# A change to a kernel

A Trainium2 kernel in raw Bass for eight cores. Each change is traced through the code before it is run; then its result is given, and at the end why.

## The inputs

From the reference program:

~~~python
D_MODEL = 1024
BATCH = 8
SEQ = 2048
DEPTH = 1
DEC_BATCH = 128
DEC_SEQ = 1
PAST_LEN = 16384
D_MIX = D_MODEL
D_RET = D_MIX // 2
D_LRU = D_MIX - D_RET
N_RET_HEADS = 4
RET_HEAD_DIM = D_RET // N_RET_HEADS
N_LRU_BLOCKS = 8
LRU_BLOCK = D_LRU // N_LRU_BLOCKS
CONV_LRU = 4
CONV_FFN = 3
D_FF = ((8 * D_MODEL // 3 + 127) // 128) * 128
CHUNK = 128
ROPE_BASE = 10000.0
LRU_C = 8.0
EPS = 1e-6
N_MOD = 6
D_PROJ = 4 * D_RET + 2 * D_LRU
def setup_inputs(seed: int = 0) -> dict:
    key = jax.random.key(seed)
    ks = jax.random.split(key, 40)
    f32 = jnp.float32
    nrm = lambda k, shape, s: jax.random.normal(k, shape, f32) * s
    L = DEPTH
    u = jax.random.uniform(ks[20], (L, D_LRU), f32, 0.9, 0.999)
    sa = u ** (1.0 / LRU_C)
    lam = jnp.log(sa) - jnp.log1p(-sa)
    return {
        "x_prompt": nrm(ks[0], (BATCH, SEQ, D_MODEL), 1.0),
        "x_sample": nrm(ks[1], (DEC_BATCH, DEC_SEQ, D_MODEL), 1.0),
        "c_prompt": nrm(ks[2], (BATCH, D_MODEL), 1.0),
        "c_sample": nrm(ks[3], (DEC_BATCH, D_MODEL), 1.0),
        "state_ret": nrm(ks[4], (L, DEC_BATCH, N_RET_HEADS, RET_HEAD_DIM, RET_HEAD_DIM), 0.5),
        "state_lru_h": nrm(ks[5], (L, DEC_BATCH, D_LRU), 0.5),
        "state_lru_conv": nrm(ks[6], (L, DEC_BATCH, CONV_LRU - 1, D_LRU), 1.0),
        "state_ffn_conv": nrm(ks[7], (L, DEC_BATCH, CONV_FFN - 1, D_FF), 1.0),
        "w_ada": nrm(ks[8], (L, D_MODEL, N_MOD * D_MODEL), 0.3 * D_MODEL ** -0.5),
        "b_ada": nrm(ks[9], (L, N_MOD * D_MODEL), 0.02),
        "g_mix": 1.0 + nrm(ks[10], (L, D_MODEL), 0.02),
        "w_in": nrm(ks[11], (L, D_MODEL, D_PROJ), D_MODEL ** -0.5),
        "conv_lru_w": nrm(ks[12], (L, CONV_LRU, D_LRU), CONV_LRU ** -0.5),
        "conv_lru_b": nrm(ks[13], (L, D_LRU), 0.02),
        "w_r": nrm(ks[14], (L, N_LRU_BLOCKS, LRU_BLOCK, LRU_BLOCK), LRU_BLOCK ** -0.5),
        "b_r": nrm(ks[15], (L, D_LRU), 0.02),
        "w_i": nrm(ks[16], (L, N_LRU_BLOCKS, LRU_BLOCK, LRU_BLOCK), LRU_BLOCK ** -0.5),
        "b_i": nrm(ks[17], (L, D_LRU), 0.02),
        "lam": lam,
        "w_out": nrm(ks[18], (L, D_MIX, D_MODEL), D_MIX ** -0.5),
        "g_ffn": 1.0 + nrm(ks[19], (L, D_MODEL), 0.02),
        "w_up_conv": nrm(ks[21], (L, D_MODEL, D_FF), D_MODEL ** -0.5),
        "w_up_gate": nrm(ks[22], (L, D_MODEL, D_FF), D_MODEL ** -0.5),
        "conv_ffn_w": nrm(ks[23], (L, CONV_FFN, D_FF), CONV_FFN ** -0.5),
        "conv_ffn_b": nrm(ks[24], (L, D_FF), 0.02),
        "w_down": nrm(ks[25], (L, D_FF, D_MODEL), D_FF ** -0.5),
        "g_final": 1.0 + nrm(ks[26], (D_MODEL,), 0.02),
    }
~~~

## The kernel

This version passes the check below. Parts that the changes do not touch are left out, as marked.

~~~python
import math
from contextlib import ExitStack
import numpy as np
import concourse.bass as bass
import concourse.mybir as mybir
from concourse.bass_utils import run_bass_kernel_spmd
F32 = mybir.dt.float32
BF16 = mybir.dt.bfloat16
AF = mybir.ActivationFunctionType
ALU = mybir.AluOpType
AX = mybir.AxisListType
D = 1024
# ... lines 13 to 17 left out
NT = 16
# ... lines 19 to 22 left out
def _consts():
# ... lines 24 to 31 left out
    cos = np.cos(ang).astype(np.float32).astype(np.float64)
    sin = np.sin(ang).astype(np.float32).astype(np.float64)
    log_g = np.log(1.0 - 2.0 ** (-5.0 - np.arange(4, dtype=np.float64)))
    inner = (np.arange(SEQ) % 512 + 1.0)[:, None]
    dec = np.concatenate([np.exp(inner * log_g[None, :]), (128.0 ** -0.5) * np.exp(-inner * log_g[None, :])], axis=1)
    tab = np.stack([dec[:, :, None] * cos[:, None, :], dec[:, :, None] * sin[:, None, :]], axis=1)
    c["rope"] = np.ascontiguousarray(tab.astype(np.float32))
    c["g512"] = [float(np.exp(512.0 * log_g[h])) for h in range(4)]
    c["g1"] = [float(np.exp(log_g[h])) for h in range(4)]
    angS = (np.float32(PAST_LEN) * inv_freq).astype(np.float32)
    cs = np.cos(angS).astype(np.float32)
    sn = np.sin(angS).astype(np.float32)
    sc = np.float32(128.0 ** -0.5)
    c["rotS"] = np.stack([cs, sn, cs * sc, sn * sc]).astype(np.float32)
    return c
CONST = _consts()
VFM = {}
_off = 0
for _n, _w in [("g_mix", 8), ("g_ffn", 8), ("g_fin", 8), ("clw", 16), ("clb", 4), ("b_r", 4), ("b_i", 4), ("lam", 4),
               ("cfw", 66), ("cfb", 22), ("b_ada", 48)]:
    VFM[_n] = (_off, _w)
    _off += _w
NVFM = _off
class Tick:
    def __init__(self, sem):
        self.sem = sem
        self.n = 0
    def __call__(self, inst):
        inst.then_inc(self.sem, 1)
        self.n += 1
        return self.n
class Fills:
    def __init__(self):
        self.n = {}
        self.place = {}
    def add(self, bank, *key):
        k = self.n.get(bank, 0)
        self.n[bank] = k + 1
        self.place[(bank,) + key] = k + 1
        return k
    def up(self, bank, *key):
        return self.place[(bank,) + key]
BANKS = ["01", "0", "1", "2", "3", "4", "5", "6", "7"]
# ... lines 75 to 81 stand in the diff
       "scan", "hc", "cat", "xci", "xcb", "bnd", "gsf", "xm"]
    + ["s_sq", "s_rs", "s_h", "s_xl", "s_qk", "s_xc", "s_qT", "s_qm", "s_krbf", "s_tg", "s_th", "s_la", "s_m", "s_hl", "s_vpe",
       "s_osum", "s_vg", "s_prod", "s_pow", "s_ret", "s_x1", "s_sq2", "s_rs2", "s_h2", "s_uc", "s_gl", "s_aT", "s_y", "s_sq3",
       "s_rs3", "s_yo"]
    + ["d_u%d" % k for k in range(6)] + ["d_u0%d" % c for c in range(4)] + ["d_u4%d" % c for c in range(4)] + ["d_dn0", "d_dn1", "d_gfin", "d_scf", "d_cfs", "d_rp", "d_ya0", "d_ya1", "d_xl0", "d_xl1", "d_xl2", "d_xl3", "yadd", "d_yp0", "d_yp1"]
    + ["u_init", "u_gelu", "u_bnd", "ysq", "yrs", "yo"]
)
def declare(nc):
    d = {}
    def din(name, shape):
        d[name] = nc.dram_tensor(name, list(shape), F32, kind="ExternalInput").ap()
    def dout(name, shape):
        d[name] = nc.dram_tensor(name, list(shape), F32, kind="ExternalOutput").ap()
    din("xp", [SEQ, D])
    din("xsT", [128, 8, NS])
    din("cT", [128, 8, 17])
    din("st_ret", [NS, 4, 128, 128])
    din("st_hT", [128, 4, NS])
    din("st_clT", [128, 4, 3, NS])
    din("st_cfT", [128, NFF, 2, NS])
    din("w_ada0", [128, 4, 4096])
    din("w_ada", [32, 128, 1024])
    din("w_in", [128, 6, 4096])
    din("w_out", [D, D])
    din("w_upc", [NFF, 128, 1024])
    din("w_upg", [NFF, 128, 1024])
    din("w_dn", [DFF, D])
    din("wr_bd", [128, 4, 128])
    din("wi_bd", [128, 4, 128])
    din("vfm", [128, NVFM])
    din("row_g_final", [D])
    for n in ["ident", "maskT", "rope", "rotS"]:
        din("c_" + n, CONST[n].shape)
    dout("yp", [SEQ, D])
    dout("ysT", [128, 8, NS])
    dout("o_retp", [4, 128, 128])
    dout("o_hpT", [128, 4])
    dout("o_clpT", [128, 4, 3])
    dout("o_cfpT", [128, NFF, 2])
    dout("o_rets", [NS, 4, 128, 128])
    dout("o_hsT", [128, 4, NS])
# ... lines 123 to 127 left out
def allocate(nc, es):
    B = {}
# ... lines 130 to 135 left out
    def at(off, name, shape, dt=F32):
        n = size[dt]
        for w in shape[1:]:
            n *= w
        off = (off + 31) // 32 * 32
        B[name] = nc.alloc_sbuf_tensor_at("sb_" + name, list(shape), dt, offset=off)
        return off + n
    o = base
    for name, shape, dt in [
        ("ident", [128, 128], F32), ("identb", [128, 128], BF16), ("ones", [128, 128], F32), ("vfm", [128, NVFM], F32),
        ("modT", [128, 6, 8, 17], F32), ("gsm", [128, 8], F32), ("gsf", [128, 8], F32), ("cf", [128, 4], F32),
# ... lines 147 to 152 left out
        ("s_hT", [128, 8, NS], BF16), ("xsT", [128, 8, NS], F32), ("s_sq", [128, 8, NS], F32), ("s_xn", [128, 8, NS], F32),
        ("s_ms", [128, NS], F32), ("s_rs", [128, NS], F32), ("s_x1", [128, 8, NS], F32), ("ucar", [128, NFF, 2], F32),
# ... lines 155 to 197 left out
        at(ht + i * 8192, "hT%d" % i, [128, 8, 512], BF16)
    at(ht + 8192, "wc3", [128, 4, 8, 128], BF16)
    m1 = ht + 16384
    at(m1, "m1", [128, 1024])
    at(m1 + 4096, "tab", [128, 2, 8, 64])
    at(m1, "wg3", [128, 4, 8, 128], BF16)
    rot = m1 + 8192
    for i in range(2):
        at(rot + 2048 * i, "rot%d" % i, [128, 1024], BF16)
        at(rot + 4096 + 2048 * i, "qkT%d" % i, [128, 8, 128], BF16)
        at(rot + 8192 + 4096 * i, "catl%d" % i, [128, 4, 512], BF16)
        at(rot + 20480 + 1024 * i, "v_bf%d" % i, [128, 512], BF16)
    for i in range(4):
        at(rot + 16384 + 1024 * i, "catr%d" % i, [128, 4, 128], BF16)
        at(rot + 4096 * i, "xe%d" % i, [128, D])
    at(rot, "aT", [128, NFF, 512], BF16)
    x1t = rot + 22528
    for i in range(2):
        at(x1t + 4096 * i, "x1t%d" % i, [128, D])
        at(x1t + 4096 * i, "yt%d" % i, [128, D])
    at(x1t, "wada1", [128, 8, 512], BF16)
    p = x1t
    for n, w in [("f_us", 1), ("f_gs", 1), ("f_cs", 2), ("f_uc", 1)]:
        p = at(p, n, [128, NFF, w * NS])
    at(p, "f_aT", [128, NFF, NS], BF16)
    gm = x1t + 8192
    at(gm, "gate_m", [128, D])
    at(gm, "gate_f", [128, D])
    xt = gm + 4096
    at(xt, "xt", [128, D])
    for name, off in [("xl0", xt), ("xl1", xt + 6144), ("xl2", xt + 10240), ("xl3", ht)]:
        at(off, name, [128, D])
    at(xt + 4096, "h", [128, D], BF16)
    at(xt + 6144, "gs_row", [128, D])
    at(xt + 10240, "sh_row", [128, D])
    st = xt + 14336
    at(st, "s_S", [128, 4, 4, 128])
    at(st, "s_tmp", [NS, 512])
    for i in range(4):
        at(st + 2048 + 1024 * i, "s_m%d" % i, [NS, 4, 64])
    at(st + 6144, "s_rot", [NS, 4, 64])
# ... lines 239 to 244 stand in the diff
    at(w0, "wada0", [128, 8, 512], BF16)
    at(w0, "s_vg", [NS, 4, 4, 128], BF16)
    at(w0 + 4096, "s_QM", [128, 4, 4, NS])
    at(w0 + 5120, "s_krbf", [NS, 512], BF16)
    at(w0 + 6144, "s_vbf", [NS, 512], BF16)
    at(w0 + 7168, "s_qT", [128, 4, NS])
    for i in range(2):
        at(w0 + 4096 * i, "xr%d" % (i + 2), [128, D])
    at(w0, "wc5", [128, 2, 8, 128], BF16)
    at(w0 + 4096, "wg5", [128, 2, 8, 128], BF16)
    m2 = w0 + 8192
    at(m2, "m2", [128, 1024])
    for i in range(2):
        at(m2 + 2048 * i, "ac%d" % (i + 1), [128, 512])
    at(m2, "junk", [128, D], BF16)
    at(m2 + 2048, "junk3", [128, D], BF16)
    at(xt, "s_c", [128, 8, 17])
    return B
def V(B, name):
    o, w = VFM[name]
    return B["vfm"][:, o:o + w]
def h4(ap):
    return ap.rearrange("p (h d) -> p h d", h=4)
def cols(i, w=128):
    return slice(i * w, (i + 1) * w)
def over(ap, n):
    return ap.unsqueeze(2).broadcast_to([ap.shape[0], ap.shape[1], n])
def xbuf(B, T):
    return B["xe%d" % T] if T < 4 else B["xt"]
def xsem(S, T):
    return S["d_xe%d" % T] if T < 4 else S["d_xt"]
def xloads(T):
    return 16 if T < 4 else 16 * (T - 3)
def norm_out(B, T):
    return B["hT%d" % ((T // 4) % 2)] if T < NT else B["hT0"]
LAST_BANKS = ["0", "1", "7"]
SQ_AT = [(8, 20), (5, 11), (5, 11)]
SCALE_AT = [(10, 22), (7, 13), (7, 13)]
def out_banks(T):
    if T < 11:
        return ("3", "2")
    n = 2 * (T - 11)
    return LAST_BANKS[n % 3], LAST_BANKS[(n + 1) % 3]
def sp_program(e, G, B, S, F):
    e.dma_start(out=B["s_c"][:], in_=G["cT"]).then_inc(S["d_c"], 16)
    e.dma_start(out=B["vfm"][:], in_=G["vfm"]).then_inc(S["d_vfm"], 16)
    e.dma_start(out=B["ident"][:], in_=G["c_ident"]).then_inc(S["d_ident"], 16)
    for T in range(4):
        e.dma_start(out=xbuf(B, T)[:], in_=G["xp"][cols(T), :]).then_inc(xsem(S, T), 16)
    e.dma_start(out=B["tab"][:], in_=G["c_rope"][cols(0)]).then_inc(S["d_tab"], 16)
    e.wait_ge(S["scT"], 1)
    sp_load_x(e, G, B, S, 4)
    e.dma_start(out=B["maskT"][:], in_=G["c_maskT"]).then_inc(S["d_mask"], 16)
    e.dma_start(out=B["xsT"][:], in_=G["xsT"]).then_inc(S["d_xs"], 16)
# ... lines 299 to 304 stand in the diff
    sp_ffn(e, G, B, S, F)
    e.wait_ge(S["d_out"], 16 * 3)
    e.wait_ge(S["d_outT"], 16 * 4)
    e.wait_ge(S["d_cfs"], 32)
    e.wait_ge(S["d_rp"], 16)
    e.wait_ge(S["d_So"], 64)
    e.wait_ge(S["d_yp0"], 16 * 8)
    e.wait_ge(S["d_yp1"], 16 * 9)
def sp_load_x(e, G, B, S, T):
    if T >= 5:
        e.wait_ge(S["hh"], T - 4)
    if T < NT:
        src = G["xp"][cols(T), :]
    else:
        t = T - NT
        if t < 12:
            e.wait_ge(S["d_x1st%d" % (t % 2)], 16 * (t // 2 + 1))
        else:
            e.wait_ge(S["d_x1r"], 64)
        src = G["x1_scr"][cols(t), :]
    e.dma_start(out=B["xt"][:], in_=src).then_inc(S["d_xt"], 16)
def sp_store_x1(e, G, B, S, T):
    e.wait_ge(S["d_acc%d" % (T % 2)], 16 * (T // 2 + 1))
    e.dma_start(out=G["x1_scr"][cols(T), :], in_=B["x1t%d" % (T % 2)][:]).then_inc(S["d_x1st%d" % (T % 2)], 16)
def sp_slot(e, G, B, S, F, tau):
    if tau >= 12:
        sp_store_S(e, G, B, S, F, tau - 12)
    if tau + 5 < NT + 4:
        sp_load_x(e, G, B, S, tau + 5)
    if tau == 11:
        e.wait_ge(S["s_prod"], 1)
        sp_load_S(e, G, B, S, 0)
# ... lines 337 to 344 stand in the diff
    if tau == 9:
        e.wait_ge(S["s_xl"], 1)
        e.wait_ge(S["d_sst"], 32)
        e.dma_start(out=G["o_clsT"][:, :, 0:2, :], in_=B["s_cl"][:, :, 1:3, :]).then_inc(S["d_outT"], 16)
        e.dma_start(out=G["o_clsT"][:, :, 2, :], in_=B["s_xl"][:]).then_inc(S["d_outT"], 16)
    if tau == 14:
        e.wait_ge(S["s_hl"], 1)
        e.dma_start(out=G["o_hsT"], in_=B["s_a"][:]).then_inc(S["d_outT"], 16)
def sp_tail(e, G, B, S, F):
    sp_load_x(e, G, B, S, NT + 4)
    e.wait_ge(S["hc"], 16)
    e.dma_start(out=G["o_hpT"], in_=B["hcar"][:]).then_inc(S["d_out"], 16)
    e.dma_start(out=G["o_clpT"], in_=B["xcar"][:]).then_inc(S["d_out"], 16)
    e.wait_ge(S["free7"], F.up("7", "kv", NT - 1))
    e.dma_start(out=G["o_retp"].rearrange("h k v -> k h v"), in_=h4(B["Z"][:, :])).then_inc(S["d_rp"], 16)
    sp_store_x1(e, G, B, S, 10)
    for T in range(12, 16):
        e.wait_ge(S["d_xr%d" % (T - 12)], 16)
        e.dma_start(out=G["x1_scr"][cols(T), :], in_=B["xr%d" % (T - 12)][:]).then_inc(S["d_x1r"], 16)
        if T == 13:
            sp_store_x1(e, G, B, S, 11)
def sp_store_S(e, G, B, S, F, g):
    e.wait_ge(S["free4"], F.up("4", "skv", g, 3))
    e.dma_start(out=G["o_rets"][4 * g:4 * g + 4].rearrange("b h k v -> k b h v"), in_=B["s_S"][:]).then_inc(S["d_So"], 16)
def sp_load_S(e, G, B, S, g):
    e.dma_start(out=B["s_S"][:], in_=G["st_ret"][4 * g:4 * g + 4].rearrange("b h k v -> k b h v")).then_inc(S["d_S"], 16)
def sp_ffn(e, G, B, S, F):
    for s in range(NST):
        if s >= 1:
            sp_store_y(e, G, B, S, 4 * s - 1)
        if s + 1 < NST:
            sp_load_x(e, G, B, S, NT + 4 * s + 5)
        if s == 0:
            sp_sample_ffn(e, G, B, S, F)
            e.wait_ge(S["full7"], F.up("7", "swo"))
            e.wait_ge(S["d_outT"], 16 * 3)
            e.dma_start(out=B["gfin"][:], in_=G["row_g_final"].partition_broadcast(128)).then_inc(S["d_gfin"], 16)
        if s + 1 < NST:
            sp_load_x(e, G, B, S, NT + 4 * s + 6)
            sp_load_x(e, G, B, S, NT + 4 * s + 7)
        if s + 2 < NST:
# ... lines 386 to 417 left out
def pe_program(e, B, S, F):
    e.wait_ge(S["scT"], 1)
    for hb in range(4):
        pe_ada(e, B, S, F, hb)
        if hb == 0:
            e.wait_ge(S["d_ident"], 16)
        if hb < 2:
            e.wait_ge(S["free5"], F.up("5", "ada", hb))
            pe_row(e, B, S, F, "23"[hb], ("sh", hb), hb, lambda k: B["modT"][:, 0, k, 16:17])
# ... lines 427 to 430 left out
    for T in range(4):
        pe_x(e, B, S, F, T)
    for tau in range(NT):
# ... lines 434 to 448 left out
def pe_ada(e, B, S, F, hb):
    w = B["wada%d" % ADA_BUF[hb]]
    e.wait_ge(S["d_w%d" % ADA_BUF[hb]], 16 * ADA_NTH[hb])
    pe_fill(e, S, F, "5", "ada", hb)
# ... lines 453 to 461 left out
def pe_x(e, B, S, F, T):
    if T < 4:
        e.wait_ge(S["h0"], T + 1)
# ... lines 465 to 477 left out
def pe_L1(e, B, S, F, i):
    s, c = divmod(i, 4)
    hT = B["hT%d" % (s % 2)]
    e.wait_ge(S["free5"], F.up("5", "x", 4 * s + 3))
# ... lines 482 to 496 left out
    T = tau
# ... lines 498 to 526 left out
def pe_qk(e, B, S, F, T):
    e.wait_ge(S["free5"], F.up("5", "x", T))
# ... lines 529 to 542 left out
def pe_o_kv(e, B, S, F, T):
# ... lines 544 to 554 left out
    for h in range(4):
        i = e.matmul(B["ps7"][:, cols(h)], B["rot%d" % a][:, cols(4 + h)], B["v_bf%d" % a][:, cols(h)],
# ... lines 557 to 577 left out
def pe_qkT(e, B, S, F, T):
    e.wait_ge(S["rot"], T + 1)
    pe_fill(e, S, F, "6", "qkT", T)
    pb = B["ps6"][:, :].bitcast(BF16)
    for h in range(8):
        i = e.transpose(pb[:, cols(h)], B["rot%d" % (T % 2)][:, cols(h)], B["identb"][:])
# ... lines 584 to 589 left out
def pe_bg(e, B, S, F, tau):
    if tau in ADA_SLOT:
# ... lines 592 to 596 left out
    if tau in (2, 3):
        e.wait_ge(S["free5"], F.up("5", "ada", 2 + tau))
        pe_row(e, B, S, F, "5", ("gm", tau - 2), tau - 2, lambda k: B["modT"][:, 2, k, 16:17])
    if 3 <= tau <= 6:
        j = tau - 3
        e.wait_ge(S["s_h"], 1)
# ... lines 603 to 625 left out
    if tau == 11:
        for half in range(2):
            e.wait_ge(S["free5"], F.up("5", "ada", 6 + half))
            pe_row(e, B, S, F, "5", ("fsh", half), half, lambda k: B["modT"][:, 3, k, 16:17])
        e.wait_ge(S["gsf"], 1)
        for half in range(2):
            pe_row(e, B, S, F, "5", ("fgs", half), half, lambda k: B["gsf"][:, k:k + 1])
# ... lines 633 to 661 left out
def pe_ffn(e, B, S, F):
    for s in range(NST):
        e.wait_ge(S["free5"], F.up("5", "x", NT + 4 * s + 3))
# ... lines 665 to 717 left out
def pe_ffn_bg(e, B, S, F, s, m):
    if (s, m) == (0, 15):
        for half in range(2):
            e.wait_ge(S["free5"], F.up("5", "ada", 10 + half))
            pe_row(e, B, S, F, "5", ("gf", half), half, lambda k: B["modT"][:, 5, k, 16:17])
# ... lines 723 to 761 left out
def act_program(e, B, S, F):
    c = Tick(S["act"])
    e.wait_ge(S["d_c"], 16)
    e.activation(B["scT"][:], B["s_c"][:], AF.Silu).then_inc(S["scT"], 1)
    e.wait_ge(S["d_vfm"], 16)
    n = c(e.activation(B["sp"][:], V(B, "lam"), AF.Exp, scale=-1.0))
    e.wait_ge(S["act"], n)
    e.activation(B["sp"][:], B["sp"][:], AF.Ln, bias=1.0).then_inc(S["sp"], 1)
    e.wait_ge(S["d_ident"], 16)
    e.activation(B["identb"][:], B["ident"][:], AF.Copy).then_inc(S["identb"], 1)
    for T in range(4):
        act_square(e, B, S, F, T, B["he%d" % T][:])
# ... lines 774 to 777 left out
    act_square(e, B, S, F, 4, B["h"][:])
    for T in range(4):
        act_x(e, B, S, F, T)
    e.wait_ge(S["d_xs"], 16)
    e.activation(B["s_sq"][:], B["xsT"][:], AF.Square).then_inc(S["s_sq"], 1)
    for tau in range(NT):
# ... lines 784 to 792 left out
def act_square(e, B, S, F, T, junk):
    e.wait_ge(xsem(S, T), xloads(T))
    if T >= 1:
        e.wait_ge(S["sq"], T)
    if T >= 4:
        e.wait_ge(S["rr"], T - 3)
    e.activation(junk, xbuf(B, T)[:], AF.Square, accum_out=B["ss"][:, T % 4:T % 4 + 1]).then_inc(S["sq"], 1)
def act_x(e, B, S, F, T):
    e.wait_ge(S["full5"], F.up("5", "x", T))
    e.activation(norm_out(B, T)[:, :, cols(T % 4)], B["ps5"][:, :].bitcast(BF16).rearrange("p (k t) -> p k t", k=8), AF.Copy
                 ).then_inc(S["free5"], 1)
def act_gates(e, B, S, F, i):
# ... lines 805 to 808 left out
    e.activation(B["u"][:], B["ps5"][:, :], AF.Tanh, bias=B["hb_r"][:, k:k + 1], scale=0.5).then_inc(S["free5"], 1)
    e.wait_ge(S["full6"], F.up("6", "L2", i))
    e.activation(B["ig"][:], B["ps6"][:, :], AF.Tanh, bias=B["hb_i"][:, k:k + 1], scale=0.5).then_inc(S["free6"], 1)
def act_decay(e, B, S, F, i, c):
    k = i % 4
    u = B["u"]
    e.wait_ge(S["free5"], F.up("5", "L2", i))
    n = c(e.activation(B["aa"][:], u[:], AF.Exp, scale=B["hcf"][:, k:k + 1], bias=B["hcf"][:, k:k + 1]))
    e.wait_ge(S["act"], n)
    n = c(e.activation(u[:], u[:], AF.Exp, scale=B["cf"][:, k:k + 1], bias=B["cf"][:, k:k + 1]))
    e.wait_ge(S["act"], n)
    e.activation(u[:], u[:], AF.Sqrt, scale=-0.25, bias=B["quarter"][:, 0:1]).then_inc(S["sqr"], 1)
def act_L1(e, B, S, F, i):
    k = i % 4
    if i >= 2:
        e.wait_ge(S["cat"], i - 1)
        e.wait_ge(S["hc"], i - 1)
    e.wait_ge(S["full2"], F.up("2", "L1", i))
    o = VFM["clw"][0] + k * 4 + 3
    e.activation(B["xc%d" % (i % 2)][:], B["ps2"][:, :], AF.Identity, scale=B["vfm"][:, o:o + 1],
                 bias=V(B, "clb")[:, k:k + 1]).then_inc(S["xci"], 1)
    e.wait_ge(S["full3"], F.up("3", "L1", i))
    e.activation(B["gl%d" % (i % 2)][:], B["ps3"][:, :], AF.Gelu_apprx_tanh).then_inc(S["free3"], 1)
def act_gn(e, B, S, F, T):
    e.wait_ge(S["rs"], T + 1)
    if T >= 1:
        e.wait_ge(S["ret"], T)
    for h in range(4):
        i = e.activation(B["gn"][:, cols(h)], B["ps4"][:, cols(h)], AF.Identity, scale=B["rs"][:, h:h + 1],
                         bias=B["nb"][:, h:h + 1])
    i.then_inc(S["free4"], 1)
def act_catr(e, B, S, F, T, bank):
    e.wait_ge(S["full" + bank], F.up(bank, "retT", T))
    if T >= 4:
        done = out_banks(T - 4)[1]
        e.wait_ge(S["full" + done], F.up(done, "O", T - 4))
    e.activation(B["catr%d" % (T % 4)][:].rearrange("p a b -> p (a b)"), B["ps" + bank][:, :].bitcast(BF16)[:, 0:512], AF.Copy
                 ).then_inc(S["free" + bank], 1)
def act_slot(e, B, S, F, tau, c):
    T = tau
    if tau >= 1:
        act_gates(e, B, S, F, tau - 1)
        act_decay(e, B, S, F, tau - 1, c)
    if T != 1:
        act_L1(e, B, S, F, T)
    e.wait_ge(S["full6"], F.up("6", "qkT", T))
    e.activation(B["qkT%d" % (T % 2)][:].rearrange("p a b -> p (a b)"), B["ps6"][:, :].bitcast(BF16), AF.Copy
                 ).then_inc(S["free6"], 1)
    if tau >= 1:
# ... lines 858 to 863 stand in the diff
    e.wait_ge(S["full1"], F.up("1", "vg", T))
# ... lines 865 to 871 stand in the diff
    act_bg(e, B, S, F, tau, c)
def act_bg(e, B, S, F, tau, c):
    if tau in (2, 3):
        act_row(e, B, S, F, "5", "gm", tau - 2, B["gate_m"])
    if 3 <= tau <= 6:
        j = tau - 3
        e.wait_ge(S["full5"], F.up("5", "sp", j))
        e.activation(B["s_proj"][:, cols(j, 512)], B["ps5"][0:NS, :], AF.Copy).then_inc(S["free5"], 1)
    if tau == 7:
        e.wait_ge(S["s_xl"], 1)
        e.activation(B["s_gl"][:].rearrange("p a b -> p (a b)"), B["ps5"][:, 4 * NS:8 * NS], AF.Gelu_apprx_tanh
                     ).then_inc(S["free5"], 1)
    if tau == 9:
        e.wait_ge(S["full5"], F.up("5", "ada", 11))
        e.wait_ge(S["s_qk"], 1)
        e.activation(B["s_krbf"][:], B["s_proj"][:, 512:1024], AF.Copy)
        e.activation(B["s_vbf"][:], B["s_proj"][:, 1024:1536], AF.Copy).then_inc(S["s_krbf"], 1)
        e.activation(B["s_tmp"][:], B["s_proj"][:, 1536:2048], AF.Tanh, scale=0.5).then_inc(S["s_tg"], 1)
    if tau == 10:
        e.wait_ge(S["free5"], F.up("5", "sg"))
        n = c(e.activation(B["s_g"][:], B["s_g"][:], AF.Tanh, scale=0.5))
        e.wait_ge(S["act"], n)
        e.activation(B["s_t"][:], B["s_g"][:, 0:4, :], AF.Copy).then_inc(S["s_th"], 1)
    if tau == 12:
        e.wait_ge(S["s_la"], 1)
        e.activation(B["s_a"][:], B["s_t"][:], AF.Exp)
        n = c(e.activation(B["s_m"][:], B["s_t"][:], AF.Exp, scale=2.0))
        e.wait_ge(S["act"], n)
        e.activation(B["s_m"][:], B["s_m"][:], AF.Sqrt, scale=-0.25, bias=B["quarter"][:, 0:1]).then_inc(S["s_m"], 1)
    if tau == 11:
        e.wait_ge(S["hs"], NT)
        e.wait_ge(S["hh"], NT - 4)
        for half in range(2):
            act_row(e, B, S, F, "5", "fsh", half, B["sh_row"])
        for half in range(2):
            act_row(e, B, S, F, "5", "fgs", half, B["gs_row"])
def act_ffn(e, B, S, F, c):
    cfw, cfb = VFM["cfw"][0], VFM["cfb"][0]
    for s in range(NST):
        for m in range(NFF + 1):
# ... lines 912 to 937 left out
            if s + 1 < NST and m in SQ_AT[s]:
                act_square(e, B, S, F, NT + 4 * s + 4 + SQ_AT[s].index(m), B["aT"][:, 20:22, :].rearrange("p a b -> p (a b)"))
            act_ffn_bg(e, B, S, F, s, m)
        e.wait_ge(S["free6"], F.up("6", "g", s, NFF - 1))
        if s + 1 < NST:
# ... lines 943 to 950 left out
            act_square(e, B, S, F, X + 2, B["junk"][:])
            act_x(e, B, S, F, X + 2)
            act_ysq(e, B, S, 4 * s, B["junk3"][:])
            act_square(e, B, S, F, X + 3, B["junk"][:])
# ... lines 955 to 989 left out
def dve_program(e, B, S, F):
# ... lines 991 to 994 left out
    e.tensor_scalar(B["hb_r"][:], V(B, "b_r"), 0.5, None, ALU.mult)
    e.tensor_scalar(B["hb_i"][:], V(B, "b_i"), 0.5, None, ALU.mult)
    for hb in range(4):
        dve_ada(e, B, S, F, hb)
        if hb >= 2:
            k = 4 * (hb - 2)
            e.wait_ge(S["free5"], F.up("5", "ada", hb))
            e.scalar_tensor_tensor(B["gsm"][:, k:k + 4], B["modT"][:, 1, k:k + 4, 16], 1.0, V(B, "g_mix")[:, k:k + 4], ALU.add,
                                   ALU.mult).then_inc(S["gsmh"], 1)
    for T in range(4):
        dve_scale(e, B, S, F, T)
        e.wait_ge(S["free3"], F.up("3", "sh", 1))
        e.wait_ge(S["hs"], T + 1)
        e.tensor_tensor(B["he%d" % T][:], xbuf(B, T)[:], B["sh_row"][:], ALU.add).then_inc(S["h0"], 1)
    for tau in range(NT):
        dve_slot(e, B, S, F, tau, c)
    dve_x1(e, B, S, F, 10, 1)
    dve_ret(e, B, S, F, NT - 2)
    dve_bn(e, B, S, F, NT - 1, c)
    dve_kv(e, B, S, F, NT - 1, c)
    dve_x1(e, B, S, F, 11, 0)
    dve_x1(e, B, S, F, 11, 1)
    dve_fin(e, B, S, F, NT - 1, c)
    dve_ffn(e, B, S, F, c)
def dve_ada(e, B, S, F, hb):
    e.wait_ge(S["full5"], F.up("5", "ada", hb))
    k = 4 * (hb % 2)
    e.tensor_tensor(B["modT"][:, hb // 2, k:k + 4, :], B["ps5"][:, 0:68].rearrange("p (c n) -> p c n", c=4),
                    over(V(B, "b_ada")[:, 4 * hb:4 * hb + 4], 17), ALU.add).then_inc(S["free5"], 1)
def dve_scale(e, B, S, F, T):
    if T == 0:
        e.wait_ge(S["free3"], F.up("3", "gs", 1))
    if T == NT:
        e.wait_ge(S["free5"], F.up("5", "fgs", 1))
    e.wait_ge(S["rr"], T + 1)
    x = xbuf(B, T)
    e.scalar_tensor_tensor(x[:], x[:], B["rstd"][:, T % 4:T % 4 + 1], B["gs_row"][:], ALU.mult, ALU.mult).then_inc(S["hs"], 1)
def dve_fin(e, B, S, F, i, c):
    s, k = divmod(i, 4)
    u, ig, xc = B["u"], B["ig"], B["xc%d" % (i % 2)]
    e.wait_ge(S["sqr"], i + 1)
    e.wait_ge(S["free2"], F.up("2", "L1", i))
    if s == 0:
        c(e.memset(u[:, 0:1], 0.5))
    n = c(e.scalar_tensor_tensor(ig[:], ig[:], 1.0, xc[:], ALU.add, ALU.mult))
    e.wait_ge(S["dve"], n)
    n = c(e.tensor_tensor(ig[:], ig[:], u[:], ALU.mult))
    e.wait_ge(S["xcb"], i + 1)
    e.wait_ge(S["dve"], n)
    init = 0.0 if s == 0 else B["hcar"][:, k:k + 1]
    e.tensor_tensor_scan(xc[:], B["aa"][:], ig[:], init, ALU.mult, ALU.add).then_inc(S["scan"], 1)
    e.wait_ge(S["scan"], i + 1)
# ... lines 1047 to 1059 stand in the diff
    e.wait_ge(S["free01"], F.up("01", "qk", T))
    e.tensor_tensor(B["rot%d" % (T % 2)][:], B["m1"][:], B["m2"][:], ALU.add).then_inc(S["rot"], 1)
def dve_kv(e, B, S, F, T, c):
    s, t = divmod(T, 4)
    sb = B["S_bf%d" % (T % 2)]
    Z = B["Z"]
    e.wait_ge(S["full7"], F.up("7", "kv", T))
    if t < 3:
        if s == 0:
            e.tensor_copy(sb[:], B["ps7"][:, :]).then_inc(S["free7"], 1)
        else:
            e.tensor_tensor(sb[:], B["ps7"][:, :], Z[:], ALU.add).then_inc(S["free7"], 1)
        return
    src = B["ps7"][:, :]
    if s > 0:
        e.wait_ge(S["free7"], F.up("7", "kv", T - 1))
        n = c(e.tensor_tensor(Z[:], src, Z[:], ALU.add))
        e.wait_ge(S["dve"], n)
        src = Z[:]
    for h in range(4):
        i = e.tensor_scalar(Z[:, cols(h)], src[:, cols(h)], CONST["g512"][h], None, ALU.mult)
    if T == NT - 1:
        i.then_inc(S["free7"], 1)
        return
    e.wait_ge(S["dve"], c(i))
    e.tensor_copy(sb[:], Z[:]).then_inc(S["free7"], 1)
def dve_bn(e, B, S, F, T, c):
    e.wait_ge(S["full4"], F.up("4", "o", T))
    if T >= 1:
        e.wait_ge(S["rs"], T)
    for h in range(4):
        i = e.bn_stats(B["stats"][:, h, :], B["ps4"][:, cols(h)])
    e.wait_ge(S["dve"], c(i))
    for h in range(4):
        i = e.bn_aggr(B["mv"][:, h, :], B["stats"][:, h, :])
    e.wait_ge(S["dve"], c(i))
    e.tensor_scalar(B["vpe"][:], B["mv"][:, :, 1], EPS, 4.0, ALU.add, ALU.mult).then_inc(S["rs_in"], 1)
def dve_conv(e, B, S, F, i, c):
    s, k = divmod(i, 4)
    xc = B["xc%d" % (i % 2)]
    e.wait_ge(S["xci"], i + 1)
    if s > 0:
        e.wait_ge(S["bnd"], i - 3)
        n = c(e.tensor_tensor(xc[:, 0:3], xc[:, 0:3], B["bnd"][:, k, :], ALU.add))
        e.wait_ge(S["dve"], n)
    for sh in (1, 2, 3):
        o = VFM["clw"][0] + k * 4 + 3 - sh
        n = c(e.scalar_tensor_tensor(xc[:, sh:512], B["ps2"][:, 0:512 - sh], B["vfm"][:, o:o + 1], xc[:, sh:512], ALU.mult,
                                     ALU.add))
        if sh < 3:
            e.wait_ge(S["dve"], n)
    e.tensor_copy(B["xcar"][:, k, :], B["ps2"][:, 509:512]).then_inc(S["free2"], 1)
def dve_x1(e, B, S, F, T, half):
    a = T % 2
    bank = out_banks(T)[half]
    e.wait_ge(S["full" + bank], F.up(bank, "O", T))
    if half == 0:
        if T == 0:
            e.wait_ge(S["free5"], F.up("5", "gm", 1))
            e.wait_ge(S["full5"], F.up("5", "ada", 8))
        elif T >= 2:
            e.wait_ge(S["d_x1st%d" % a], 16 * (T // 2))
    e.tensor_tensor(B["x1t%d" % a][:, cols(half, 512)], B["ps" + bank][:, :], B["gate_m"][:, cols(half, 512)], ALU.mult
                    ).then_inc(S["free" + bank], 1)
def dve_x1_last(e, B, S, F, T):
    if T == 12:
        e.wait_ge(S["d_So"], 64)
    for half, bank in enumerate(out_banks(T)):
        e.wait_ge(S["full" + bank], F.up(bank, "O", T))
        e.tensor_tensor(B["xr%d" % (T - 12)][:, cols(half, 512)], B["ps" + bank][:, :], B["gate_m"][:, cols(half, 512)], ALU.mult
                        ).then_inc(S["free" + bank], 1)
def dve_ret(e, B, S, F, t):
    e.wait_ge(S["free4"], F.up("4", "o", t))
    e.wait_ge(S["free1"], F.up("1", "vg", t))
# ... lines 1134 to 1148 stand in the diff
        dve_kv(e, B, S, F, tau - 1, c)
    if T != 1:
        dve_conv(e, B, S, F, T, c)
# ... lines 1152 to 1194 stand in the diff
        e.tensor_tensor(B["s_g"][:], B["ps5"][:, 0:8 * NS].rearrange("p (a b) -> p a b", a=8), over(B["vfm"][:, o:o + 8], NS),
# ... lines 1196 to 1201 stand in the diff
        e.wait_ge(S["dve"], n)
        n = c(e.tensor_tensor(B["s_tmp"][:], pr[:, 0:512], pr[:, 512:1024], ALU.mult))
        e.wait_ge(S["dve"], n)
        e.tensor_reduce(B["s_qk"][:], h4(B["s_tmp"][:, :]), AX.X, ALU.add).then_inc(S["s_prod"], 1)
    if tau == 11:
        pr = B["s_proj"]
        e.wait_ge(S["s_prod"], 1)
        e.wait_ge(S["s_th"], 1)
        n = c(e.scalar_tensor_tensor(B["s_t"][:], B["s_t"][:], 1.0, over(B["hcf"][:, :], NS), ALU.add, ALU.mult))
        e.wait_ge(S["dve"], n)
        e.scalar_tensor_tensor(B["s_g"][:, 4:8, :], B["s_g"][:, 4:8, :], 1.0, B["s_xc"][:], ALU.add, ALU.mult
                               ).then_inc(S["s_la"], 1)
        e.tensor_tensor(h4(pr[:, 0:512]), h4(pr[:, 1024:1536]), over(B["s_qk"][:, :], 128), ALU.mult).then_inc(S["s_osum"], 1)
    if tau == 13:
        ig = B["s_g"][:, 4:8, :]
        e.wait_ge(S["s_m"], 1)
        e.wait_ge(S["d_sst"], 32)
        e.wait_ge(S["s_la"], 1)
        c(e.tensor_tensor(ig, ig, B["s_m"][:], ALU.mult))
        n = c(e.tensor_tensor(B["s_a"][:], B["s_a"][:], B["s_h0"][:], ALU.mult))
        e.wait_ge(S["dve"], n)
        n = c(e.tensor_tensor(B["s_a"][:], B["s_a"][:], ig, ALU.add))
        e.wait_ge(S["dve"], n)
        e.tensor_tensor(B["s_catT"][:, 4:8, :], B["s_a"][:], B["s_gl"][:], ALU.mult).then_inc(S["s_hl"], 1)
def dve_s_group(e, B, S, F, g):
    st, osum = B["s_S"], B["s_proj"][:, 0:512]
    e.wait_ge(S["full5"], F.up("5", "so", g))
    e.wait_ge(S["s_osum"], g + 1)
    e.tensor_tensor(osum, B["ps5"][0:NS, :], osum, ALU.add).then_inc(S["free5"], 1)
    if g < 3:
        e.wait_ge(S["free5"], F.up("5", "so", g))
        e.nop().then_inc(S["s_osum"], 1)
    for h in range(4):
        bank = SKV_BANK[h]
        e.wait_ge(S["full" + bank], F.up(bank, "skv", g, h))
        e.scalar_tensor_tensor(st[:, :, h, :], st[:, :, h, :], CONST["g1"][h],
                               B["ps" + bank][:, :].rearrange("p (b v) -> p b v", b=4), ALU.mult, ALU.add
                               ).then_inc(S["free" + bank], 1)
def dve_s_norm(e, B, S, src, j, g, c):
    c(e.tensor_tensor(B["s_xn"][:], B[src][:], B["s_rs"][:, :].unsqueeze(1).broadcast_to([128, 8, NS]), ALU.mult))
    n = c(e.scalar_tensor_tensor(B["s_sq"][:], B["modT"][:, j + 1, :, 0:NS], 1.0, over(V(B, g), NS), ALU.add, ALU.mult))
    e.wait_ge(S["dve"], n)
    n = c(e.tensor_tensor(B["s_xn"][:], B["s_xn"][:], B["s_sq"][:], ALU.mult))
    e.wait_ge(S["dve"], n)
    return e.tensor_tensor(B["s_hT"][:], B["s_xn"][:], B["modT"][:, j, :, 0:NS], ALU.add)
def dve_s_rope(e, B, S, F, c):
    e.wait_ge(S["d_rot"], 16)
    e.wait_ge(S["free5"], F.up("5", "sp", 1))
    n = 0
    for j in range(2):
        x = h4(B["s_proj"][:, cols(j, 512)])
        cosb = B["s_rot"][:, 2 * j:2 * j + 1, :].broadcast_to([NS, 4, 64])
        sinb = B["s_rot"][:, 2 * j + 1:2 * j + 2, :].broadcast_to([NS, 4, 64])
        if n:
            e.wait_ge(S["dve"], n)
        e.tensor_tensor(B["s_m0"][:], x[:, :, 0:64], cosb, ALU.mult)
        e.tensor_tensor(B["s_m1"][:], x[:, :, 64:128], sinb, ALU.mult)
        e.tensor_tensor(B["s_m2"][:], x[:, :, 0:64], sinb, ALU.mult)
        n = c(e.tensor_tensor(B["s_m3"][:], x[:, :, 64:128], cosb, ALU.mult))
        e.wait_ge(S["dve"], n)
        e.tensor_tensor(x[:, :, 0:64], B["s_m0"][:], B["s_m1"][:], ALU.subtract)
        i = e.tensor_tensor(x[:, :, 64:128], B["s_m2"][:], B["s_m3"][:], ALU.add)
        if j == 0:
            n = c(i)
    i.then_inc(S["s_qk"], 1)
def dve_s_conv(e, B, S, c):
    w = V(B, "clw").rearrange("p (c k) -> p c k", k=4)
    e.wait_ge(S["d_sst"], 32)
    e.wait_ge(S["s_xl"], 1)
    n = c(e.tensor_tensor(B["s_xc"][:], B["s_xl"][:], over(w[:, :, 3], NS), ALU.mult))
    e.wait_ge(S["dve"], n)
    n = c(e.tensor_tensor(B["s_xc"][:], B["s_xc"][:], over(V(B, "clb"), NS), ALU.add))
    for k in range(3):
        c(e.tensor_tensor(B["s_a"][:], B["s_cl"][:, :, k, :], over(w[:, :, k], NS), ALU.mult))
        e.wait_ge(S["dve"], c.n)
        n = c(e.tensor_tensor(B["s_xc"][:], B["s_xc"][:], B["s_a"][:], ALU.add))
        e.wait_ge(S["dve"], n)
    e.tensor_copy(B["s_xcb"][:], B["s_xc"][:]).then_inc(S["s_xc"], 1)
def dve_ffn(e, B, S, F, c):
    cfw = VFM["cfw"][0]
    for s in range(NST):
        for m in range(NFF + 1):
# ... lines 1284 to 1311 left out
            if s + 1 < NST and m in SCALE_AT[s]:
                dve_scale(e, B, S, F, NT + 4 * s + 4 + SCALE_AT[s].index(m))
# ... lines 1314 to 1318 left out
        for t in range(4):
# ... lines 1320 to 1322 left out
            for cb in range(2):
# ... lines 1324 to 1329 left out
                if T == 0 and cb == 0:
                    e.wait_ge(S["free5"], F.up("5", "gf", 1))
# ... lines 1332 to 1340 left out
            if s + 1 < NST and t < 2:
                dve_scale(e, B, S, F, NT + 4 * s + 6 + t)
# ... lines 1343 to 1345 left out
def dve_s_up(e, B, S, F, c):
    w = V(B, "cfw").rearrange("p (m k) -> p m k", k=3)
# ... lines 1348 to 1358 left out
    e.tensor_tensor(uc[:], uc[:], over(V(B, "cfb"), NS), ALU.add).then_inc(S["s_uc"], 1)
# ... lines 1360 to 1362 left out
def dve_s_down(e, B, S, F):
    e.wait_ge(S["full7"], F.up("7", "sdn"))
    e.tensor_tensor(B["s_xn"][:], B["ps7"][:, 0:8 * NS].rearrange("p (a b) -> p a b", a=8), B["modT"][:, 5, :, 0:NS], ALU.mult
# ... lines 1366 to 1377 left out
def dve_ffn_bg(e, B, S, F, s, m, c):
    if (s, m) == (0, 2):
        osum = B["s_proj"][:, 0:512]
        e.wait_ge(S["free5"], F.up("5", "so", 3))
# ... lines 1382 to 1399 left out
    if (s, m) == (0, 11):
        e.wait_ge(S["full7"], F.up("7", "swo"))
        e.tensor_tensor(B["s_x1"][:], B["ps7"][:, 0:8 * NS].rearrange("p (a b) -> p a b", a=8), B["modT"][:, 2, :, 0:NS], ALU.mult
                        ).then_inc(S["free7"], 1)
        e.wait_ge(S["free7"], F.up("7", "swo"))
        e.tensor_tensor(B["s_x1"][:], B["s_x1"][:], B["xsT"][:], ALU.add).then_inc(S["s_x1"], 1)
# ... lines 1406 to 1408 left out
    if (s, m) == (0, 17):
        e.wait_ge(S["s_rs2"], 1)
        dve_s_norm(e, B, S, "s_x1", 3, "g_ffn", c).then_inc(S["s_h2"], 1)
# ... lines 1412 to 1414 left out
    if (s, m) == (1, 18):
        e.wait_ge(S["s_rs3"], 1)
        n = c(e.tensor_tensor(B["s_xn"][:], B["s_xn"][:], B["s_rs"][:, :].unsqueeze(1).broadcast_to([128, 8, NS]), ALU.mult))
        e.wait_ge(S["dve"], n)
        e.tensor_tensor(B["s_xn"][:], B["s_xn"][:], over(V(B, "g_fin"), NS), ALU.mult).then_inc(S["s_yo"], 1)
# ... lines 1420 to 1424 left out
    for T in range(4):
# ... lines 1426 to 1435 left out
    for T in range(4):
# ... lines 1437 to 1443 left out
    for tau in range(NT):
# ... lines 1445 to 1449 left out
def pool_load_ada(e, G, B, S, F, hb):
    if hb >= 4:
        e.wait_ge(S["full5"], F.up("5", "ada", ADA_BEFORE[hb]))
# ... lines 1453 to 1471 left out
    if tau in ADA_LOAD:
# ... lines 1473 to 1490 left out
def pool_tail(e, G, B, S, F, c):
# ... lines 1492 to 1496 left out
    e.wait_ge(S["rot"], NT)
# ... lines 1498 to 1502 left out
    for T in range(12, NT):
# ... lines 1504 to 1547 left out
def pool_bg(e, G, B, S, F, tau, c):
    if tau == 1:
        e.wait_ge(S["free5"], F.up("5", "ss1"))
        e.tensor_tensor(B["s_rs"][:], B["s_ms"][:], B["nhalf"][:], ALU.pow).then_inc(S["s_rs"], 1)
    if 10 <= tau <= 13:
        pool_s_masks(e, B, S, F, tau - 10, c)
def pool_s_masks(e, B, S, F, g, c):
    if g == 0:
        e.wait_ge(S["free5"], F.up("5", "sqT"))
# ... lines 1557 to 1581 left out
def pool_ffn(e, G, B, S, F, c):
# ... lines 1583 to 1596 left out
    w = V(B, "cfw").rearrange("p (m k) -> p m k", k=3)
    for s in range(NST):
# ... lines 1599 to 1601 left out
        if s + 1 < NST:
            if s == 0:
                e.wait_ge(S["free7"], F.up("7", "ss2"))
                e.tensor_tensor(B["s_rs"][:], B["s_ms"][:], B["nhalf"][:], ALU.pow).then_inc(S["s_rs2"], 1)
# ... lines 1606 to 1609 left out
        if s == 1:
            e.wait_ge(S["free7"], F.up("7", "ss3"))
            e.tensor_tensor(B["s_rs"][:], B["s_ms"][:], B["nhalf"][:], ALU.pow).then_inc(S["s_rs3"], 1)
# ... lines 1613 to 1657 left out
    G = declare(nc)
    F = Fills()
    with ExitStack() as es:
        B = allocate(nc, es)
        S = {n: es.enter_context(nc.semaphore(n)) for n in SEMS}
# ... lines 1663 to 1703 left out
def kernel(x_prompt, x_sample, c_prompt, c_sample, state_ret, state_lru_h, state_lru_conv, state_ffn_conv,
           w_ada, b_ada, g_mix, w_in, conv_lru_w, conv_lru_b, w_r, b_r, w_i, b_i, lam, w_out, g_ffn,
# ... lines 1706 to 1712 left out
    vfm = np.concatenate([_fm(f(g_mix)[0]), _fm(f(g_ffn)[0]), _fm(f(g_final)), clw_fm, _fm(f(conv_lru_b)[0]),
# ... lines 1714 to 1724 left out
    for i in range(N_CORES):
# ... lines 1726 to 1728 left out
        m["xsT"] = _fmt(f(x_sample)[sl, 0, :], 8)
# ... lines 1730 to 1754 left out
~~~

## The check

Each version is built for the chip and then run in the instruction-level simulator with its race detector on. The run must end, and the outputs must be finite and agree with the reference within bounds. A version can fail by a data race, a semaphore race, a deadlock, NaN or inf, wrong values, a read of memory that it has not written, or a refusal by the build. The simulator fills memory that was never written with NaN and refuses most reads of bytes that still belong to an earlier tile.

## Change 1, to the kernel above

~~~diff
--- before.py
+++ after.py
@@ -75,7 +75,7 @@
 SEMS = (
     ["full" + b for b in BANKS] + ["free" + b for b in BANKS]
     + ["dve", "act", "pool"]
-    + ["d_ident", "d_vfm", "d_c", "d_xs", "d_mask", "d_rot", "d_sst", "d_tab", "d_xt", "d_xe0", "d_xe1", "d_xe2", "d_xe3",
+    + ["d_ident", "d_vfm", "d_c", "d_xs", "d_mask", "d_rot", "d_sst", "d_tab", "d_tab1", "d_xt", "d_xe0", "d_xe1", "d_xe2", "d_xe3",
        "d_w0", "d_w1", "d_w2", "d_w3", "d_wri", "d_wout"] + ["d_win%d" % j for j in range(6)]
     + ["d_acc0", "d_acc1", "d_x1st0", "d_x1st1", "d_xr0", "d_xr1", "d_xr2", "d_xr3", "d_x1r", "d_out", "d_outT", "d_S", "d_So"]
     + ["identb", "sp", "cst", "scT", "mods", "gsmh", "row", "sq", "rr", "hs", "h0", "hh", "rs_in", "rs", "ret", "rot", "tg", "sqr",
@@ -239,6 +239,7 @@
     at(st + 8192, "s_proj", [NS, 2048])
     for i in range(2):
         at(st + 4096 * i, "xr%d" % i, [128, D])
+    at(st + 8192 + 2048, "tab1", [128, 2, 8, 64])
     at(st, "wc4", [128, 4, 8, 128], BF16)
     at(st + 8192, "wg4", [128, 4, 8, 128], BF16)
     w0 = st + 16384
@@ -299,6 +300,8 @@
     e.dma_start(out=B["s_h0"][:], in_=G["st_hT"]).then_inc(S["d_sst"], 16)
     e.dma_start(out=B["s_cl"][:], in_=G["st_clT"]).then_inc(S["d_sst"], 16)
     e.dma_start(out=B["s_rot"][:], in_=G["c_rotS"].partition_broadcast(NS)).then_inc(S["d_rot"], 16)
+    e.wait_ge(S["h0"], 1)
+    e.dma_start(out=B["tab1"][:], in_=G["c_rope"][cols(1)]).then_inc(S["d_tab1"], 16)
     for tau in range(NT):
         sp_slot(e, G, B, S, F, tau)
     sp_tail(e, G, B, S, F)
@@ -337,8 +340,8 @@
     if 12 <= tau <= 14:
         e.wait_ge(S["d_So"], 16 * (tau - 11))
         sp_load_S(e, G, B, S, tau - 11)
-    if tau + 1 < NT:
-        e.wait_ge(S["rot"], tau + 1)
+    if 1 <= tau and tau + 1 < NT:
+        e.wait_ge(S["rot"], 1 if tau == 1 else tau + 1)
         e.dma_start(out=B["tab"][:], in_=G["c_rope"][cols(tau + 1)]).then_inc(S["d_tab"], 16)
     if 6 <= tau:
         sp_store_x1(e, G, B, S, tau - 6)
@@ -858,6 +861,7 @@
         act_gn(e, B, S, F, tau - 1)
     act_x(e, B, S, F, tau + 4)
     if T == 0:
+        act_square(e, B, S, F, 5, B["h"][:])
         act_L1(e, B, S, F, 1)
     e.wait_ge(S["full0"], F.up("0", "vg", T))
     e.activation(B["v_bf%d" % (T % 2)][:], B["ps0"][:, :], AF.Copy).then_inc(S["free0"], 1)
@@ -865,7 +869,7 @@
     if T >= 2:
         e.wait_ge(S["ret"], T - 1)
     e.activation(B["sg%d" % (T % 2)][:], B["ps1"][:, :], AF.Tanh, scale=0.5).then_inc(S["tg"], 1)
-    if tau + 5 < NT + 4:
+    if 1 <= tau and tau + 5 < NT + 4:
         act_square(e, B, S, F, tau + 5, B["h"][:])
     if tau >= 2:
         act_catr(e, B, S, F, tau - 2, "6")
@@ -1047,13 +1051,17 @@
     e.tensor_copy(B["hcar"][:, k:k + 1], xc[:, 511:512]).then_inc(S["hc"], 1)
 def dve_rope(e, B, S, F, T):
     e.wait_ge(S["full01"], F.up("01", "qk", T))
-    e.wait_ge(S["d_tab"], 16 * (T + 1))
+    if T == 1:
+        e.wait_ge(S["d_tab1"], 16)
+    else:
+        e.wait_ge(S["d_tab"], 16 * max(T, 1))
     if T >= 1:
         e.wait_ge(S["rot"], T)
     v = B["ps01"][:, :].rearrange("p (h t d) -> p h t d", h=8, t=2)
     m1 = B["m1"][:, :].rearrange("p (h t d) -> p h t d", h=8, t=2)
     m2 = B["m2"][:, :].rearrange("p (h t d) -> p h t d", h=8, t=2)
-    cos, sin = B["tab"][:, 0], B["tab"][:, 1]
+    tab = B["tab1" if T == 1 else "tab"]
+    cos, sin = tab[:, 0], tab[:, 1]
     e.tensor_tensor(m1, v, cos.unsqueeze(2).broadcast_to([128, 8, 2, 64]), ALU.mult)
     e.scalar_tensor_tensor(m2[:, :, 0, :], v[:, :, 1, :], -1.0, sin, ALU.mult, ALU.mult)
     e.tensor_tensor(m2[:, :, 1, :], v[:, :, 0, :], sin, ALU.mult).then_inc(S["free01"], 1)
@@ -1134,15 +1142,14 @@
     if t >= 2:
         e.wait_ge(S["full6"], F.up("6", "retT", t - 2))
     e.tensor_tensor(B["ret%d" % (t % 2)][:], B["gn"][:], B["sg%d" % (t % 2)][:], ALU.mult).then_inc(S["ret"], 1)
-BG_EARLY = (5, 6, 7, 10)
 def dve_slot(e, B, S, F, tau, c):
     T = tau
     if tau >= 6:
         dve_x1(e, B, S, F, tau - 6, 1)
     if tau >= 2:
         dve_ret(e, B, S, F, tau - 2)
-    dve_scale(e, B, S, F, tau + 4)
     if T != 1:
+        dve_scale(e, B, S, F, tau + 4)
         dve_rope(e, B, S, F, T)
     if tau >= 1:
         dve_bn(e, B, S, F, tau - 1, c)
@@ -1152,43 +1159,35 @@
     if T == 0:
         dve_rope(e, B, S, F, 1)
         dve_conv(e, B, S, F, 1, c)
+        dve_scale(e, B, S, F, 5)
     if tau >= 1:
         dve_fin(e, B, S, F, tau - 1, c)
-    if tau in BG_EARLY:
-        dve_bg(e, B, S, F, tau, c)
+    if tau >= 5:
+        dve_bg_out(e, B, S, F, tau)
     e.wait_ge(S["full4"], F.up("4", "sc", T))
     if T == 0:
         e.wait_ge(S["d_mask"], 16)
     e.tensor_tensor(h4(B["PT"][:, :]), h4(B["ps4"][:, :]), B["maskT"][:, :].unsqueeze(1).broadcast_to([128, 4, 128]), ALU.mult
                     ).then_inc(S["free4"], 1)
+    if tau < 5:
+        dve_bg_out(e, B, S, F, tau)
     sg = B["sg%d" % (T % 2)]
     e.wait_ge(S["tg"], T + 1)
     e.scalar_tensor_tensor(sg[:], sg[:], 1.0, B["ps1"][:, :], ALU.add, ALU.mult).then_inc(S["free1"], 1)
-    if tau not in BG_EARLY:
-        dve_bg(e, B, S, F, tau, c)
+    dve_bg(e, B, S, F, tau, c)
     if 11 <= tau <= 14:
         dve_s_group(e, B, S, F, tau - 11)
     if tau >= 5:
         dve_x1(e, B, S, F, tau - 5, 0)
-def dve_bg(e, B, S, F, tau, c):
+def dve_bg_out(e, B, S, F, tau):
     if tau in ADA_SLOT:
         dve_ada(e, B, S, F, ADA_SLOT[tau])
-    if tau == 6:
-        e.wait_ge(S["free5"], F.up("5", "ada", 9))
-        e.scalar_tensor_tensor(B["gsf"][:], B["modT"][:, 4, :, 16], 1.0, V(B, "g_ffn"), ALU.add, ALU.mult).then_inc(S["gsf"], 1)
     if tau == 1:
         e.wait_ge(S["full5"], F.up("5", "ss1"))
         e.tensor_scalar(B["s_ms"][:], B["ps5"][:, 0:NS], 1.0 / D, EPS, ALU.mult, ALU.add).then_inc(S["free5"], 1)
-    if tau == 2:
-        e.wait_ge(S["s_rs"], 1)
-        dve_s_norm(e, B, S, "xsT", 0, "g_mix", c).then_inc(S["s_h"], 1)
     if tau == 7:
         e.wait_ge(S["full5"], F.up("5", "lg"))
         e.tensor_copy(B["s_xl"][:].rearrange("p a b -> p (a b)"), B["ps5"][:, 0:4 * NS]).then_inc(S["s_xl"], 1)
-    if tau == 8:
-        dve_s_rope(e, B, S, F, c)
-    if tau == 9:
-        dve_s_conv(e, B, S, c)
     if tau == 10:
         o = VFM["b_r"][0]
         e.wait_ge(S["full5"], F.up("5", "sg"))
@@ -1196,6 +1195,18 @@
                         ALU.add).then_inc(S["free5"], 1)
         e.wait_ge(S["full5"], F.up("5", "sqT"))
         e.tensor_copy(B["s_qT"][:].rearrange("p h b -> p (h b)"), B["ps5"][:, 0:4 * NS]).then_inc(S["free5"], 1)
+def dve_bg(e, B, S, F, tau, c):
+    if tau == 6:
+        e.wait_ge(S["free5"], F.up("5", "ada", 9))
+        e.scalar_tensor_tensor(B["gsf"][:], B["modT"][:, 4, :, 16], 1.0, V(B, "g_ffn"), ALU.add, ALU.mult).then_inc(S["gsf"], 1)
+    if tau == 2:
+        e.wait_ge(S["s_rs"], 1)
+        dve_s_norm(e, B, S, "xsT", 0, "g_mix", c).then_inc(S["s_h"], 1)
+    if tau == 8:
+        dve_s_rope(e, B, S, F, c)
+    if tau == 9:
+        dve_s_conv(e, B, S, c)
+    if tau == 10:
         pr = B["s_proj"]
         e.wait_ge(S["s_tg"], 1)
         n = c(e.scalar_tensor_tensor(pr[:, 1536:2048], B["s_tmp"][:], 1.0, pr[:, 1536:2048], ALU.add, ALU.mult))
~~~

### Trace

1. The diff, hunk by hunk.
 - `SEMS`: adds `d_tab1`.
 - `allocate`: adds `tab1` at `st + 8192 + 2048`, `[128, 2, 8, 64]` F32.
 - `sp_program`: waits `h0 >= 1`, then loads rope table 1 into `tab1`.
 - `sp_slot`: `tab` is reloaded from tau 1 on; at tau 1 the wait is `rot >= 1`.
 - `act_slot`: `act_square(5)` moves ahead of `act_L1(1)` in slot 0; the late call starts at tau 1.
 - `dve_rope`: T = 1 uses `tab1`/`d_tab1`; the others wait `16 * max(T, 1)` on `d_tab`.
 - `dve_slot`: `dve_scale(5)` moves from slot 1 to slot 0, after `dve_conv(1)`. `BG_EARLY` goes; background work splits into `dve_bg_out` (bank 5 readers) and `dve_bg`.

2. Semaphore number. The printed list makes about 150 names, and one more stays under the 256 on the core, of which some are reserved. `d_tab1` has one increment of 16 and one wait for 16. Legal.

3. Bytes of `tab1`. Per partition 2*8*64*4 = 4096, so `st+10240` to `st+14336`. `s_proj` (`[NS, 2048]`, 8192 bytes) runs from `st+8192` to `st+16384`, so `tab1` covers its columns 512 to 1535. `s_S` and `xr1` end at `st+8192`; `s_rot` ends at `st+7168`; `sh_row` ends at `xt+14336 = st`; `w0 = st+16384`. `wg4` at `st+8192` is an FFN weight buffer. The region lay inside space already used, so it needs no growth.

4. Can `s_proj` be written while `tab1` is still read? `act_bg` writes `s_proj[:, cols(j, 512)]` at tau 3 to 6. ACT passes `full6 >= F.up("6", "qkT", 1)` in slot 1. That fill comes after PE's `e.wait_ge(S["rot"], T + 1)`, here rot 2. rot 2 comes from the rope add for T = 1, which waits on `free01` raised by the last of the three table readers. VectorE is a strict FIFO queue with a drain between operations in the Trainium skill; here the explicit `free01` wait sits before the add as well. The first overwrite is therefore two slots behind an ordered point. Closed by the `rot` wait in `pe_qkT`.

5. Is anything in these bytes before the `tab1` load? The weights `wada2` and `wada3` and the `he` buffers are placed in omitted lines. The wait `h0 >= 1` follows `dve_scale(0)`, which waits `free3` of `("gs", 1)`; the `gs` rows need `gsm`, which needs ada 2 and 3. All four first ada fills are consumed by then. Whether an `he` buffer lies there cannot be read off; every printed placement relative to `st` is clear.

6. Does the new `h0` wait block SP? Before it SP has issued c, vfm, ident, x 0 to 3, tab, x 4, mask, the sample inputs and `s_rot`. `h0` 1 needs x 0, the ada weights (Pool) and the rows. None of these is issued by SP after the wait. No cycle.

7. Count `d_tab`. Loads are table 0, then at tau 1 table 2, at tau 2 table 3, up to tau 14 with table 15. After table T with T >= 2 the value is 16*T: table 2 gives 32, table 3 gives 48, table 15 gives 240. `dve_rope` waits 16 at T = 0, 32 at T = 2, 240 at T = 15. They match. Table 2 is issued after `rot >= 1`, which itself follows the wait for 16, so no two loads share the count in flight. Overwrite safety: at tau 1 rope 0 has finished and rope 1 does not read `tab`; at tau 2 the wait is rot 3, so rope 2 has read. At tau 14 it is rot 15.

8. `act_square(5)` earlier, with `B["h"]` as junk. It waits `d_xt >= 32`, `sq >= 5`, `rr >= 2`. Is `h` still read by PE for x 4? `act_x(4)` stands just before and waits `full5` of x 4, so the transposes are done. Does x 5 arrive? SP slot 0 issues it after `hh >= 1`, whose value for T = 4 is needed by PE x 4 already. `ss` column 1 was consumed at `rr >= 2`. The later calls start at tau 1 with T = 6, so T = 5 is neither repeated nor lost.

9. `dve_scale(5)` in slot 0. `hs` order: slot 0 scales 4 and 5, slot 1 none, slot 2 scales 6; the `if T != 1` guard keeps one call per T. It waits `rr >= 6`. Is that wait a cycle? ACT's `act_square(5)` precedes `act_L1(1)`, and `dve_conv(1)` needs `xci` 2 from that, so the square has been issued by the time DVE arrives. The remaining producer is Pool's `rr` step, whose slot is omitted; a Pool wait on DVE work after this point (PT or `sg` of slot 0) would be a hang, but no printed line shows one. In-place writing of `xt` is safe, since `rr` 6 follows the square's read, and SP loads x 6 only after `hh >= 2`. Pool's write of `h` for T = 5 waits on the normalised `xt` by its dataflow, and the `hs` 6 it relies on still follows `sq` 6.

10. Does ACT stop PE or DVE in slot 0? DVE reaches `dve_rope(1)` after `dve_conv(0)`. It needs qk 1 from PE, `free01` of qk 0 and `d_tab1`; ACT is waiting only for x 5 at worst, and x 5 depends on scale 4 at the start of DVE's slot. The chain is scale 4, hh 1, load, square 5, L1 1, conv 1, rr 6, scale 5. It has no loop in the printed lines.

11. Background split, tau below 5. `dve_bg_out` now runs before the `tg` wait. Could PE's fill need `free1` of the same slot? In slots 1 to 4, bank 1 is next refilled for qk of the following T. For slot 0, rope 1 already precedes PT and `sg` on DVE, so qk 1 cannot need slot 0's `free1`. The rest of PE's slot order is omitted.

12. tau 5 and up. Early reads in 5, 6, 7 and 10 existed before, so PE's `pe_bg` there cannot need PT of the same slot. New are ada reads at 8 and 9, if `ADA_SLOT` (omitted) has them; `act_bg` at tau 9 waits `full5` of ada 11, so no ada comes later than that slot. A PE order that differs at 8 and 9 from its neighbours is not shown.

13. Deferred parts. `gsf` at tau 6 comes after ada 9 and before PE's tau 11 wait on `gsf`. At tau 2, `s_norm` still waits `s_rs`, made from the `ss1` read at tau 1. At tau 10 the `pr` block moves late: its waits on `s_tg` and ticks go with it, `s_prod` is still raised in slot 10, and SP and DVE wait for it at tau 11. The `sg` read with `s_g` and the `sqT` copy stay early, as ACT's `s_g` Tanh and Pool's masks need. Names used in the two functions (`pr`, `o`, `c`) are each defined where used; `dve_bg_out` passes no `c` and uses none.

14. Weighing. The riskiest new access is the `tab1` load in bytes that `s_proj` takes later; `rot` in `pe_qkT` closes it, and `h0` covers the ada phase before it. The next risk is the `rr >= 6` wait in slot 0, which is open only in Pool's omitted slot, and the PE order at 8 and 9. Counts, guards and table indices agree on all trips. The forecast is a pass, with a deadlock as the main alternative.

Verdict before the run: it passes the check (chance of passing: 80 in 100).

### Result

The version passed the check.

## Why change 1 passed

A near version deadlocked:

~~~text
DeadlockException: Deadlock detected!
simulate(): machine quiescent with 5 timeline(s) still parked — deadlock:
  Core 0: DVE is stuck at I-7980 (EventSemaphore, just before kernel.py:1063): d_tab1 (Sem129) is 0 and must be >= 16. Nothing found on this core adds to it.
  Core 0: ACT is stuck at I-6603 (EventSemaphore, just before kernel.py:865): full0 (Sem101) is 0 and must be >= 1. PE I-527 (Matmult, kernel.py:477) would add 1, but comes 9 instructions after I-518, where PE is stuck; 32 more instructions would add to it.
[cut]
~~~

From that version to this one:

~~~diff
--- before.py
+++ after.py
@@ -301,4 +301,6 @@
     e.dma_start(out=B["s_cl"][:], in_=G["st_clT"]).then_inc(S["d_sst"], 16)
     e.dma_start(out=B["s_rot"][:], in_=G["c_rotS"].partition_broadcast(NS)).then_inc(S["d_rot"], 16)
+    e.wait_ge(S["h0"], 1)
+    e.dma_start(out=B["tab1"][:], in_=G["c_rope"][cols(1)]).then_inc(S["d_tab1"], 16)
     for tau in range(NT):
         sp_slot(e, G, B, S, F, tau)
~~~

The easiest place to break was the new wait in `dve_rope`: for T = 1 it takes `e.wait_ge(S["d_tab1"], 16)` instead of a count on `d_tab`. No load of `tab` adds to `d_tab1`. The one producer is the DMA in `sp_program`, `e.dma_start(out=B["tab1"][:], ...).then_inc(S["d_tab1"], 16)`. It stands before the slot loop, behind `h0 >= 1`, which the DVE raises before its own slots, so SP can reach it without help from slot 0.

The near version lacks exactly those two lines. Its message reports the DVE parked on `d_tab1`, 0 where 16 is needed, with "Nothing found on this core adds to it". ACT, parked on `full0`, is one of the other four timelines; PE stands 9 instructions before the Matmult that would first add to it. That PE waits on the stuck DVE is likely; its own line is cut.

The deciding rule comes from the code and the message: a wait needs an increment of that semaphore that can run.

The other counts agree. Tables 0, 2, ..., 15 bring `d_tab` to 16, 32, ..., 240, which `16 * max(T, 1)` matches. `tab1` covers `s_proj` columns 512 to 1535, first rewritten at tau 4, after the `rot` wait for 2 in `pe_qkT`. No chip run is given.

The trace in hindsight. The forecast was right. Step 2 decided it, with one increment of 16 for one wait of 16; steps 6 and 7 carried it.

Step 10 is false in "ACT is waiting only for x 5 at worst": in the near run ACT is parked on `full0`, past `act_square` of 5, while the DVE waits for `d_tab1`. Step 4 is false in "two slots behind": tau 3 writes columns 0 to 511, so the first overlap with `tab1` is tau 4, three slots after slot 1.

Steps 5, 9, 11 and 12 rested on left-out lines. The pass settles, for the simulator, that neither the `rr` wait in slot 0 nor PE's order at 8 and 9 hangs, and that the unseen buffers raise no race.

To carry over. When one trip of a loop is moved to its own buffer and semaphore, check that the new load is issued, outside the loop that skips it, before the wait that needs it, and recount the old semaphore for the remaining trips.
